# Two-layer conditioned backbone with neighborhood attention, S5 scan, GLU and attention

A Trainium2 kernel in Tile, and a series of changes to it. Each change is traced through the code, then its result is given.

The kernel splits activations and weights into a high and a low float32r part, and `mm3` adds three matmuls per tile in PSUM. `Stream` loads, splits and hands out weight pieces in the order of its `ws.add` calls, and `aform` and `bform` take them with `ws.get`. Generators such as `s5` and `na_head` run as background work: a cost model in `Clock` decides when `pump` advances them, `force` steps one until it is done and `drain` steps all to their end, and `Slots` counters limit how many steps hold buffers at once. Results that cross phases, among them `Ud`, `Yd`, `Bd`, `Gd` and `Vd`, pass through DRAM tiles. The schedule is manual, so each engine's instructions keep the order in which the code writes them, while semaphores and tile slots follow from the tracked reads and writes.

## The inputs

The reference program's inputs, by name, type and shape:

~~~text
x: float32 [1, 256, 2048]
c: float32 [1, 2048]
ctx: float32 [1, 256, 2048]
c_ctx: float32 [2048]
ada_w: float32 [2, 2048, 6144]
ada_b: float32 [2, 6144]
ln_g: float32 [2, 2048]
ln_b: float32 [2, 2048]
ev_w_in: float32 [1, 2048, 6144]
ev_w_out: float32 [1, 2048, 2048]
na_rpb: float32 [1, 8, 15, 31]
s5_a_re: float32 [1, 2, 64, 64]
s5_a_im: float32 [1, 2, 64, 64]
s5_log_dt: float32 [1, 2, 64]
s5_b_re: float32 [1, 2, 64, 64, 16]
s5_b_im: float32 [1, 2, 64, 64, 16]
s5_c_re: float32 [1, 2, 64, 16, 64]
s5_c_im: float32 [1, 2, 64, 16, 64]
s5_d: float32 [1, 1024]
s5_glu_w: float32 [1, 1024, 1024]
s5_glu_b: float32 [1, 1024]
od_w_in: float32 [1, 2048, 5120]
od_w_out: float32 [1, 2048, 2048]
q_norm_g: float32 [1, 128]
k_norm_g: float32 [1, 128]
~~~

## The kernel

This version passes the check below. Parts that the changes do not touch are left out, as marked.

~~~python
import math
from contextlib import ExitStack
import numpy as np
import concourse.bass as bass
import concourse.tile as tile
from concourse import mybir
from concourse._compat import with_exitstack
from concourse.masks import make_identity
import concourse._compat as _compat
def _warn_once_fixed(msg, *args, **kwargs):
    kwargs.pop("level", None)
    pass
_compat.warn_once_per_call_stack = _warn_once_fixed
_compat.log.warn_once_per_call_stack = _warn_once_fixed
try:
    import concourse.bass as _b
    _b.log.warn_once_per_call_stack = _warn_once_fixed
except Exception:
    pass
F32 = mybir.dt.float32
F32R = mybir.dt.float32r
I32 = mybir.dt.int32
AF = mybir.ActivationFunctionType
OP = mybir.AluOpType
AX = mybir.AxisListType
P = 128
D = 2048
T = 256
NT = 512
KT = D // P
HD = 128
SCALE = HD ** -0.5
ALPHA = 4.0 ** 0.25
EV_IN = 6144
OD_IN = 5120
NAH = 8
G = 64
GH = 32
Q = 8
NC_ = NT // Q
LN_EPS = 1e-6
RMS_EPS = 1e-6
def dram(t, offset, ap):
    return bass.AP(tensor=t.tensor, offset=t.offset + offset, ap=ap)
class Clock:
    def __init__(self):
        self.t = {"pe": 0.0, "dve": 0.0, "act": 0.0, "dma": 0.0}
        self.last = ("pe", 0.0)
        self.ready = 0.0
    def now(self):
        return self.t["pe"]
    def add(self, e, cost):
        if e == "pe":
            self.t[e] += cost
        else:
            le, lt = self.last
            self.t[e] = max(self.t[e], self.t["pe"], lt if le != e else 0.0) + cost
        self.last = (e, self.t[e])
        self.ready = max(self.ready, self.t[e])
    def dma(self, words):
        self.t["dma"] = max(self.t["dma"], self.t["pe"]) + words * 4 / 300e3
        self.ready = max(self.ready, self.last[1] + 2.5, self.t["dma"] + 2.5)
def _free(ap):
    n = 1
    for d in ap.shape[1:]:
        n *= d
    return n
class Timed:
    def __init__(self, eng, kind, clock):
        self.eng, self.kind, self.clock = eng, kind, clock
# ... lines 71 to 98 left out
def backbone(ctx: ExitStack, tc: tile.TileContext, A, out):
    nc = tc.nc
    clock = Clock()
    V, S, PE = Timed(nc.vector, "dve", clock), Timed(nc.scalar, "act", clock), Timed(nc.tensor, "pe", clock)
    GP, SY = Timed(nc.gpsimd, "dma", clock), Timed(nc.sync, "dma", clock)
    const = ctx.enter_context(tc.tile_pool(name="const", bufs=1))
    small = ctx.enter_context(tc.tile_pool(name="small", bufs=3))
    wpool = ctx.enter_context(tc.tile_pool(name="wpool", bufs=3))
    bigp = ctx.enter_context(tc.tile_pool(name="bigp", bufs=1))
    mm = ctx.enter_context(tc.tile_pool(name="mm", bufs=2, space=bass.MemoryType.PSUM))
    bb = ctx.enter_context(tc.tile_pool(name="bb", bufs=6, space=bass.MemoryType.PSUM))
    dr = ctx.enter_context(tc.tile_pool(name="dr", bufs=1, space=bass.MemoryType.DRAM))
    ctx.enter_context(tc.manual_schedule())
    def bank():
        return bb.tile([P, 512], F32, name="b")
    def mbank():
        return mm.tile([P, 512], F32, name="m")
    def act(o, i, f=AF.Copy, **kw):
        return S.activation(o, i, f, **kw)
    ident = const.tile([P, P], F32, name="ident")
    make_identity(nc, ident)
    big_h = bigp.tile([P, KT, NT], F32R, name="big_h")
    big_l = bigp.tile([P, KT, NT], F32R, name="big_l")
    tabs = const.tile([P, 320], F32, name="tabs")
# ... lines 123 to 127 left out
    vrow = const.tile([nrow, P], F32, name="vrow")
# ... lines 129 to 133 left out
    vcol = const.tile([P, nrow], F32, name="vcol")
    V.tensor_copy(vcol, pv[:, :nrow])
    cst = const.tile([P, KT, 32], F32, name="cst")
    V.memset(cst, 0.0)
    cth = small.tile([P, 32], F32, name="cth")
    act(cth, vcol[:, 0:32], AF.Tanh, scale=0.5)
    chf = small.tile([P, 32], F32, name="chf")
# ... lines 141 to 144 left out
    oh4 = const.tile([4, 4, 32], F32, name="oh4")
    for j in range(4):
        V.tensor_copy(oh4[:, j], ident[:4, j:j + 1].to_broadcast([4, 32]))
    mod = [const.tile([P, 2, 2, KT], F32, name=f"mod{l}") for l in range(2)]
    class Stream:
        PIECE = 1024
        def __init__(self):
            self.jobs, self.raw, self.hi, self.tl = [], {}, {}, {}
            self.i = self.nl = self.nh = self.ns = 0
            self.q = SY
        def add(self, w, ld, k0, nk, c0, ncol):
            n = self.PIECE // ncol
            for k in range(k0, k0 + nk, n):
                self.jobs.append((w, ld, k, min(n, k0 + nk - k), c0, ncol))
        def load(self):
            w, ld, k0, nk, c0, ncol = self.jobs[self.nl]
            r = wpool.tile([P, self.PIECE], F32, name="wraw", bufs=4)
            self.q.dma_start(r[:, :nk * ncol].rearrange("p (k n) -> p k n", k=nk),
                         dram(w, k0 * P * ld + c0, [[ld, P], [P * ld, nk], [1, ncol]]))
            self.raw[self.nl] = r
            self.nl += 1
        def high(self):
            _, _, _, nk, _, ncol = self.jobs[self.nh]
            h = wpool.tile([P, self.PIECE], F32R, name="whi", bufs=4)
            act(h[:, :nk * ncol], self.raw[self.nh][:, :nk * ncol])
            self.hi[self.nh] = h
            self.nh += 1
        def low(self):
            _, _, _, nk, _, ncol = self.jobs[self.ns]
            n = nk * ncol
            r, h = self.raw.pop(self.ns), self.hi.pop(self.ns)
            l = wpool.tile([P, self.PIECE], F32R, name="wlo", bufs=3)
            V.tensor_sub(l[:, :n], r[:, :n], h[:, :n])
            self.tl[self.ns] = (h[:, :n].rearrange("p (k n) -> p k n", k=nk),
                                l[:, :n].rearrange("p (k n) -> p k n", k=nk))
            self.ns += 1
# ... lines 181 to 193 left out
        def get(self):
            self.fill()
            self.i += 1
            return self.tl.pop(self.i - 1)
    ws = Stream()
    W_IN, W_OUT, W_GLU = A["ev_w_in"], A["ev_w_out"], A["s5_glu_w"]
    X_IN, X_OUT = A["od_w_in"], A["od_w_out"]
    bg = []
    def background(g):
        bg.append([g, clock.now()])
        return bg[-1]
    def force(b, done=lambda: False):
        while b in bg and not done():
            clock.t["pe"] = max(clock.t["pe"], b[1])
            step(b)
    LEAD = 2.0
    def due(hint):
        if hint == "dve":
            return clock.t["dve"] - LEAD
        return clock.ready + 0.2
    def step(b):
        clock.ready = clock.now()
        clock.last = ("pe", clock.now())
        try:
            b[1] = due(next(b[0]))
        except StopIteration:
            bg.remove(b)
    def pump():
        more = True
        while more:
            more = False
            for b in list(bg):
                if b[1] <= clock.now():
                    step(b)
                    more = True
    def drain():
        while bg:
            b = min(bg, key=lambda b: b[1])
            clock.t["pe"] = max(clock.t["pe"], b[1])
            step(b)
    def seq(*gens):
        for g in gens:
            yield from g
    def mm3(ps, wh, wl, xh, xl, start, stop):
        PE.matmul(ps, wh, xh, start=start, stop=False)
        PE.matmul(ps, wh, xl, start=False, stop=False)
        PE.matmul(ps, wl, xh, start=False, stop=stop)
    def aform(t0, n, nk=KT, xh=None, xl=None):
        xh, xl = (big_h, big_l) if xh is None else (xh, xl)
        ps = mbank()
        for k in range(nk):
            if k % 8 == 0:
                wh, wl = ws.get()
            mm3(ps[:, :n], wh[:, k % 8, :], wl[:, k % 8, :], xh[:, k, t0:t0 + n], xl[:, k, t0:t0 + n],
                k == 0, k == nk - 1)
            if k % 2 == 1:
                pump()
        return ps
    def bform(t0, korder=tuple(range(KT))):
        ps = mbank().rearrange("p (t n) -> p t n", t=2)
        for a in range(4):
            wh, wl = ws.get()
            for t in range(2):
                c = t0 + t * P
# ... lines 258 to 269 left out
    def ada_columns(l, s, ps, row, n, base):
        for q in range(n // P):
            PE.transpose(ps[:, q * P:(q + 1) * P], row[:, q * P:(q + 1) * P], ident)
    def rsqrt(y, v, n, tmp):
        yi = y.bitcast(I32)
        V.tensor_scalar(yi, v.bitcast(I32), 1, None, op0=OP.logical_shift_right)
        V.tensor_scalar(yi, yi, -1.0, float(0x5F3759DF), op0=OP.mult, op1=OP.add)
        for _ in range(4):
            V.tensor_mul(tmp, y, y)
            V.scalar_tensor_tensor(tmp, tmp, -0.5, v, op0=OP.mult, op1=OP.mult)
            V.scalar_tensor_tensor(y, tmp, 1.5, y, op0=OP.add, op1=OP.mult)
    NA_ACC = 6
    UB = 4 * 1024
    for b in range(8):
        for c in (0, 512):
            ws.add(W_IN, EV_IN, 2 * b, 2, UB + c, min(512, NA_ACC * P - c))
    for m in range(NA_ACC, 8):
        ws.add(W_IN, EV_IN, 0, KT, UB + m * P, P)
    for m in range(8):
        ws.add(W_IN, EV_IN, 0, KT, 5 * 1024 + m * P, P)
    for m in range(8):
        ws.add(W_IN, EV_IN, 0, KT, 3 * 1024 + m * P, P)
    for m in range(8):
        ws.add(W_IN, EV_IN, 0, KT, 2 * 1024 + m * P, P)
    for m in range(8):
        ws.add(W_GLU, 1024, 0, 8, m * P, P)
    for h in range(NAH):
        for s in range(2):
            ws.add(W_IN, EV_IN, 0, KT, s * 1024 + h * P, P)
    for half in range(2):
        for n in range(8):
            for ko in (1, 0):
                ws.add(W_OUT, D, ko * 8, 8, n * 256, 256)
    for half in range(2):
        for n in range(4):
            for ko in (0, 1):
                ws.add(X_IN, OD_IN, ko * 8, 8, 2048 + n * 256, 256)
    for hp in range(8):
        for ko in (0, 1):
            ws.add(X_IN, OD_IN, ko * 8, 8, hp * 256, 256)
        for hh in range(2):
            ws.add(X_IN, OD_IN, 0, KT, 3072 + (2 * hp + hh) * P, P)
    for n in range(8):
        for ko in (0, 1):
            ws.add(X_OUT, D, ko * 8, 8, n * 256, 256)
    Ud = dr.tile([1024, 512], F32, name="Ud")
    Yd = [dr.tile([P, 512], F32, name=f"Yd{m}") for m in range(8)]
    Bd = [dr.tile([P, 512], F32, name=f"Bd{m}") for m in range(8)]
    Gd = [dr.tile([P, 512], F32, name=f"Gd{m}") for m in range(8)]
    Vd = [dr.tile([P, 512], F32, name=f"Vd{m}") for m in range(8)]
    Nd = dr.tile([2, P, D], F32, name="Nd")
    Rd = dr.tile([NAH * 7, 64, 64], F32, name="Rd")
    class Slots:
        def __init__(self, n):
            self.n = n
        def take(self):
            while not self.n:
                clock.ready = clock.now() + 0.5
                yield
            self.n -= 1
        def give(self):
            self.n += 1
    def several(fs, width):
        live, fs = [], list(fs)
        while fs or live:
            while fs and len(live) < width:
                live.append([fs.pop(0), clock.t["dve"] - LEAD])
            b = min(live, key=lambda b: b[1])
            if b[1] <= clock.now():
                clock.ready = clock.now()
                clock.last = ("pe", clock.now())
                try:
                    b[1] = due(next(b[0]))
                except StopIteration:
                    live.remove(b)
            if live:
                b = min(live, key=lambda b: b[1])
            clock.ready = max(clock.now(), b[1])
            yield
    CG = math.sqrt(2.0 / math.pi)
    T5 = {}
    def s5_params(sp, pp):
        l8 = sp.tile([P, 2, 2, G], F32, name="l8")
        pe_t = sp.tile([P, 10, 2, G], F32, name="pe_t")
        bbar = sp.tile([P, 2, G + 1, 16], F32, name="bbar")
        cc = sp.tile([P, 2, G, 16], F32, name="cc")
        dcol = sp.tile([32, G], F32, name="dcol")
        zk = sp.tile([32, 8, 16], F32, name="zk")
        T5.update(l8=l8, pe_t=pe_t, bbar=bbar, cc=cc, dcol=dcol, zk=zk)
        ldt = pp.tile([P, G], F32, name="ldt")
        for k in range(2):
            GP.dma_start(ldt[64 * k:64 * k + 64], dram(A["s5_log_dt"], k * G, [[0, 64], [1, G]]))
        an = pp.tile([G, 2, 2, 64], F32, name="an")
        for s, nm in enumerate(("s5_a_re", "s5_a_im")):
            GP.dma_start(an[:, s], dram(A[nm], 0, [[64, G], [G * 64, 2], [1, 64]]))
        dn = pp.tile([G, 16], F32, name="dn")
# ... lines 366 to 369 left out
        def load_nat(nm):
            t = pp.tile([G, 2048], F32, name="nat")
            if "_b_" in nm:
                GP.dma_start(t.rearrange("g (k n) -> g k n", k=2),
                             dram(A[nm], 0, [[1024, G], [G * 1024, 2], [1, 1024]]))
            else:
                for k in range(2):
                    GP.dma_start(t.rearrange("g (c k p) -> g c k p", c=16, k=2)[:, :, k],
                                 dram(A[nm], k * G * 1024, [[1024, G], [64, 16], [1, 64]]))
            nat[nm] = t
        def params(nm):
            t = nat.pop(nm)
            for c8 in range(2):
                p = mbank()
                for c_ in range(8):
                    c = c8 * 8 + c_
                    src = t[:, c::16] if "_b_" in nm else t[:, c * P:(c + 1) * P]
                    PE.transpose(p[:, c_ * G:(c_ + 1) * G], src, ident[:G, :G])
                act(dst[nm][:, :, c8 * 8:c8 * 8 + 8], p.rearrange("p (c g) -> p g c", c=8))
# ... lines 389 to 394 left out
        am = pp.tile([P, 2, G], F32, name="am")
# ... lines 396 to 407 left out
        def tl(nm):
            if nm not in names:
                names[nm] = pp.tile([P, G], F32, name="d_" + nm)
            return names[nm]
        def ts(o, i, a, b=None, op0=OP.mult, op1=OP.add):
            if b is None:
                V.tensor_scalar(o, i, a, None, op0=op0)
            else:
                V.tensor_scalar(o, i, a, b, op0=op0, op1=op1)
        MAGIC = 12582912.0
# ... lines 418 to 471 left out
        pw = pp.tile([P, 10, 2, G], F32, name="pw")
# ... lines 473 to 476 left out
        den, nr, f = tl("t0"), tl("t1"), pp.tile([P, 2, G], F32, name="f")
# ... lines 478 to 492 left out
        tp4 = pp.tile([P, 4, G], F32, name="tp4")
# ... lines 494 to 519 left out
        tb = pp.tile([P, G, 16], F32, name="tb")
# ... lines 521 to 534 left out
    def s5():
        l8, pe_t, bbar, cc, dcol, zk = (T5[n] for n in ("l8", "pe_t", "bbar", "cc", "dcol", "zk"))
        sp = s5p.enter_context(tc.tile_pool(name="sp", bufs=1, side="right", reuse_waits="tile"))
        St = sp.tile([P, NC_ + 1, 2, G], F32, name="St")
        V.memset(St[:, 0], 0.0)
        sub = ExitStack()
        def subpool(nm):
            sub.close()
            return sub.enter_context(tc.tile_pool(name=nm, bufs=1, side="right", reuse_waits="tile"))
        dp = subpool("s5d")
        pd_t = dp.tile([P, 8, 2, G], F32, name="pd_t")
        V.tensor_copy(pd_t[:64], pe_t[:64, 7::-1])
        V.tensor_copy(pd_t[64:], pe_t[64:, 9:1:-1])
        def load_u(pool, bt):
            u = pool.tile([P, 4, NC_], F32, name="ub", bufs=4)
            SY.dma_start(u, dram(Ud, bt * 4 * 16 * 512, [[64, P], [16 * 512, 4], [1, 64]]))
            return u
        def revj(a):
            return a.rearrange("p (b j) -> p b j", b=2)[:, :, ::-1]
        q_dd, q_dT = Slots(3), Slots(2)
        def drive(bt):
            gs = slice(4 * bt, 4 * bt + 4)
            yield from q_dd.take()
            U = load_u(dp, bt)
            d = dp.tile([P, 2, 4, 16, Q], F32, name="dd", bufs=3)
            t = dp.tile([P, 4, 16, Q], F32, name="dt_")
            b_ = [bbar[:, s, gs, :, None].to_broadcast([P, 4, 16, Q]) for s in range(2)]
            p_ = [pd_t[:, :, s, gs].rearrange("p i g -> p g i")[:, :, None, :].to_broadcast([P, 4, 16, Q])
                  for s in range(2)]
            V.tensor_mul(d[:, 0], b_[0], p_[0])
            V.tensor_mul(t, b_[1], p_[1])
            V.tensor_sub(d[:, 0], d[:, 0], t)
            V.tensor_mul(d[:, 1], b_[0], p_[1])
            V.tensor_mul(t, b_[1], p_[0])
            V.tensor_add(d[:, 1], d[:, 1], t)
            yield
            yield from q_dT.take()
            ps = [bank(), bank()]
            for g in range(4):
                for s in range(2):
                    o = ps[g // 2].rearrange("p (g s n) -> p g s n", g=2, s=2)[:, g % 2, s]
                    PE.transpose(o, d[:, s, g].rearrange("p c i -> p (c i)"), ident)
            dT = dp.tile([P, 4, 2, P], F32, name="dT", bufs=2)
            for i in range(2):
                act(dT[:, 2 * i:2 * i + 2].rearrange("p g s n -> p (g s n)"), ps[i])
            q_dd.give()
            yield
            pw_ = bank().rearrange("p (g s j) -> p g s j", g=4, s=2)
            for g in range(4):
                for s in range(2):
                    PE.matmul(pw_[:64, g, s], dT[:, g, s, :64], U[:, g], start=True, stop=True)
                    PE.matmul(pw_[64:, g, s].rearrange("p (b j) -> p b j", b=2), dT[:, g, s, 64:],
                              revj(U[:, g]), start=True, stop=True)
            act(St[:, 1:, :, gs].rearrange("p j s g -> p g s j"), pw_)
            q_dT.give()
            yield
        yield from several((drive(bt) for bt in range(16)), 4)
        cp = subpool("s5c")
        for j in range(NC_):
            t1 = cp.tile([P, 2, G], F32, name="sc1", bufs=2)
            t2 = cp.tile([P, 2, G], F32, name="sc2", bufs=2)
# ... lines 596 to 598 left out
            V.tensor_add(St[:, j + 1], t1, t2)
            yield "dve" if j + 1 < NC_ else None
        for b in range(2):
            sv = St[64:, 32 * b:32 * b + 32]
            tmp = cp.tile([P, 16, 2, G], F32, name="rtmp")
            act(tmp[64:], sv[:, :16])
            act(sv[:, :16], sv[:, 31:15:-1])
            act(sv[:, 16:], tmp[64:, ::-1])
            yield
        kpl = subpool("s5k")
        q_e, q_kp, q_tt, q_ys = Slots(2), Slots(2), Slots(3), Slots(2)
        def outp(bt):
            gs = slice(4 * bt, 4 * bt + 4)
            yield from q_e.take()
            U = load_u(kpl, bt)
            e = kpl.tile([P, 2, 4, 10, 16], F32, name="ee", bufs=2)
            t = kpl.tile([P, 4, 10, 16], F32, name="et")
            c_ = [cc[:, s, gs, None, :].to_broadcast([P, 4, 10, 16]) for s in range(2)]
# ... lines 617 to 624 left out
            di = kpl.tile([32, 4, 32], F32, name="di", bufs=2)
            V.tensor_mul(di, ident[:32, None, :32].to_broadcast([32, 4, 32]),
                         dcol[:, gs, None].to_broadcast([32, 4, 32]))
            yield
            yield from q_kp.take()
            k0 = bank()[:, :P]
            k1 = bank()[:, :P]
            bf = bbar.rearrange("p s g c -> p s (g c)")
            for g in range(4):
                PE.matmul(k0[32 * g:32 * g + 32], di[:, g], zk.rearrange("p m c -> p (m c)"),
                          start=True, stop=False, tile_position=(0, 32 * g))
            for s in range(2):
                for g in range(4):
                    c0 = (4 * bt + g) * 16
                    PE.matmul(k0[32 * g:32 * g + 32], bf[:64, s, c0:c0 + 32],
                              e[:64, s, g, 0:8].rearrange("p m c -> p (m c)"),
                              start=False, stop=s == 1, tile_position=(0, 32 * g))
                for g in range(4):
                    c0 = (4 * bt + g) * 16
                    PE.matmul(k1[32 * g:32 * g + 32], bf[64:, s, c0:c0 + 32],
                              e[64:, s, g, 2:10].rearrange("p m c -> p (m c)"),
                              start=s == 0, stop=s == 1, tile_position=(64, 32 * g))
            kp = kpl.tile([P, 240], F32, name="kp", bufs=2)
            act(kp[:, 112:], k0)
            act(kp[:, :112], k1[:, :112])
            V.tensor_add(kp[:, 112:128], kp[:, 112:128], k1[:, 112:])
            py = bank()[:, :256].rearrange("p (g j) -> p g j", g=4)
            for g in range(4):
                for s in range(2):
                    PE.matmul(py[:, g], e[:, s, g, 1:9].rearrange("p m c -> p (m c)"), St[:, :NC_, s, 4 * bt + g],
                              start=(g == 0 and s == 0), stop=False, skip_group_check=True)
            q_e.give()
            yield
            yield from q_tt.take()
            tt = kpl.tile([P, 4, P], F32, name="tt", bufs=3)
            for g in range(4):
                SY.dma_start(tt[:, g], bass.AP(tensor=kp.tensor, offset=kp.offset + 32 * g * 240 + 112,
                                               ap=[[240, 16], [-16, 8], [1, P]]))
            q_kp.give()
            yield
            yield from q_ys.take()
            for g in range(4):
                PE.matmul(py[:, g], tt[:, g], U[:, g], start=False, stop=True, skip_group_check=True)
            ys = kpl.tile([P, 4, NC_], F32, name="ys", bufs=2)
            yt = kpl.tile([P, 4, NC_], F32, name="yt", bufs=2)
            act(ys, py)
            act(yt, py, AF.Square)
            V.tensor_scalar(yt, yt, 0.044715, 1.0, op0=OP.mult, op1=OP.add)
            V.tensor_mul(yt, yt, ys)
            q_tt.give()
            yield
            act(yt, yt, AF.Tanh, scale=CG)
            act(ys, ys, scale=0.5)
            V.scalar_tensor_tensor(ys, yt, 1.0, ys, op0=OP.add, op1=OP.mult)
            yield
            for g in range(4):
                GP.dma_start(dram(Yd[bt // 2], ((bt % 2) * 4 + g) * 16 * 512, [[64, 8], [512, 16], [1, 64]]), ys[:, g])
            q_ys.give()
            yield
        yield from several((outp(bt) for bt in range(16)), 4)
        sub.close()
    s5t = ExitStack()
    tb5 = s5t.enter_context(tc.tile_pool(name="tb5", bufs=1))
    pp5 = ExitStack()
    pp = pp5.enter_context(tc.tile_pool(name="pp5", bufs=1))
    with tc.tile_pool(name="st", bufs=1, side="right", reuse_waits="tile") as st:
        NB, BK, BC = 8, 2, 256
        xs, ap_, when = {}, {}, {}
        b4 = {}
        def load_x(b):
            t = st.tile([P, 4, BC], F32, name="xs", bufs=2)
            for i, a in enumerate((A["ctx"], A["x"])):
                SY.dma_start(t[:, 2 * i:2 * i + 2, :],
                             dram(a, b * BC, [[D, P], [P * D, 2], [1, BC]]))
            xs[b] = t
        def load_ada(n):
# ... lines 701 to 703 left out
            if kq == 0:
                load_x(b)
                b4[b] = st.tile([4, P], F32, name="b4", bufs=2)
                for s in range(2):
                    GP.dma_start(b4[b][2 * s:2 * s + 2], dram(adb, s * D + b * BC, [[P, 2], [1, P]]))
            t = st.tile([P, 4, 2, BC], F32, name="adp", bufs=4)
            clock.ready = 0.0
            for s in range(2):
                SY.dma_start(t[:, :, s, :], dram(adw, kq * 4 * P * 3 * D + s * D + b * BC,
                                                 [[3 * D, P], [P * 3 * D, 4], [1, BC]]))
            ap_[n], when[n] = t, clock.ready
# ... lines 715 to 733 left out
        def ada_done(b):
            ps = apsum.pop(b)
            row = st.tile([P, P], F32, name="arow")
            act(row, ps[:, :P])
            pt = mbank()
            PE.transpose(pt[:, :P], row, ident)
            ptv = pt[:, :P].rearrange("p (s h v) -> p s v h", s=2, h=2)[:, :, 0:2]
            V.tensor_copy(mod[0][:, 0, :, 2 * b:2 * b + 2], ptv[:, 0])
            V.tensor_scalar(mod[0][:, 1, :, 2 * b:2 * b + 2], ptv[:, 1], 1.0, None, op0=OP.add)
        def make_h(b):
            for kk in range(BK):
# ... lines 745 to 748 left out
                hf = st.tile([P, NT], F32, name="hf")
# ... lines 750 to 755 left out
        def first(b, i, wh, wl):
            ct = i % 4
            for k in range(BK):
                kt = BK * b + k
                mm3(acc[i], wh[:, k, ct * P:(ct + 1) * P], wl[:, k, ct * P:(ct + 1) * P],
                    big_h[:, kt, :], big_l[:, kt, :], kt == 0, kt == KT - 1)
        for n in range(4):
            load_ada(n)
        ws.q = GP
        for n in range(4):
            ada_piece(n)
        s5b = background(s5_params(tb5, pp))
        ws.fill()
        for b in range(NB):
            ada_done(b)
            make_h(b)
            for i in range(NA_ACC):
                if i % 2 == 0:
                    ada_piece(4 * (b + 1) + i // 2)
                if i % 4 == 0:
                    w = ws.get()
                first(b, i, *w)
                pump()
            ada_piece(4 * (b + 1) + 3)
        ws.q = SY
    force(s5b)
    pp5.close()
    ph1 = ExitStack()
    Ad = [dr.tile([2, D], F32, name=f"Ad{l}") for l in range(2)]
    uvp = ExitStack()
    uev = uvp.enter_context(tc.tile_pool(name="uev", bufs=2, side="right", reuse_waits="tile"))
    def u_out(m, ps):
        up = uev.tile([P, Q, NC_], F32, name="up")
        act(up, ps.rearrange("p (j i) -> p i j", i=Q))
        GP.dma_start(Ud[m * P:(m + 1) * P, :], up.rearrange("p i j -> p (i j)"))
    for m in range(NA_ACC):
        u_out(m, acc[m])
    for m in range(NA_ACC, 8):
        u_out(m, aform(0, NT))
    uvp.close()
    clock.t["pe"] = max(clock.t.values())
    ev = ph1.enter_context(tc.tile_pool(name="ev", bufs=1, side="right", reuse_waits="tile"))
    def twosilu(o, ps):
        th = ev.tile([P, NT], F32, name="th")
        act(th[:, :ps.shape[1]], ps, AF.Tanh, scale=0.5)
        V.scalar_tensor_tensor(o, th[:, :ps.shape[1]], 1.0, ps, op0=OP.add, op1=OP.mult)
    s5p = ExitStack()
    background(s5())
    for m in range(24):
        ps = aform(0, NT)
        gt = ev.tile([P, NT], F32, name="gt")
        if m < 16:
            twosilu(gt, ps)
        else:
            act(gt, ps)
        GP.dma_start((Bd + Gd + Vd)[m], gt)
    drain()
    s5p.close()
    s5t.close()
    ph1.close()
    ap2 = ctx.enter_context(tc.tile_pool(name="ap2", bufs=2, reuse_waits="tile"))
    ada_have = set()
    def ada_quad(l, s):
        bt = ap2.tile([4, 2, 256], F32, name="abias", bufs=1)
        GP.dma_start(bt, dram(adb, l * 3 * D + s * D, [[256, 4], [1024, 2], [1, 256]]))
        ps = bank()
        tiles, when = {}, {}
        def load(n):
            if n < 2 * KT:
                k, i = divmod(n, 2)
                tiles[n] = ap2.tile([P, 1024], F32, name="aw", bufs=3)
                clock.ready = 0.0
                SY.dma_start(tiles[n], dram(adw, (l * D + k * P) * 3 * D + s * D + i * 1024, [[3 * D, P], [1, 1024]]))
                when[n] = clock.ready
        load(0)
        load(1)
        for n in range(2 * KT):
            k, i = divmod(n, 2)
            load(n + 2)
            clock.ready = when[n]
            yield
            t = tiles.pop(n)
            for j in range(4):
                PE.matmul(ps[32 * j:32 * j + 32, i * 256:i * 256 + 256], cst[:, k, :], t[:, j * 256:j * 256 + 256],
                          start=n == 0, stop=False, tile_position=(0, 32 * j), skip_group_check=True)
        for j in range(4):
            PE.matmul(ps[32 * j:32 * j + 32], oh4[:, j], bt.rearrange("j i n -> j (i n)"), start=False, stop=True,
                      tile_position=(0, 32 * j), skip_group_check=True)
        if s == 2:
            row = ap2.tile([P, 512], F32, name="arow2", bufs=1)
            act(row, ps)
            yield
            for j in range(4):
                SY.dma_start(dram(Ad[l], j * 256, [[D, 2], [1024, 2], [1, 256]]),
                             row[32 * j:32 * j + 2].rearrange("p (i n) -> p i n", i=2))
            yield
        else:
            row = ap2.tile([P, 512], F32, name="arow2", bufs=1)
            act(row, ps)
            yield
            pt = bank()
            for q in range(4):
                PE.transpose(pt[:, q * P:(q + 1) * P], row[:, q * P:(q + 1) * P], ident)
            ptv = pt.rearrange("p (i q j v) -> p i q j v", i=2, q=2, j=4)
            for v in range(2):
                for i in range(2):
                    V.tensor_scalar(mod[l][:, s, v, 8 * i:8 * i + 8].rearrange("p (j q) -> p q j", j=4),
                                    ptv[:, i, :, :, v], float(s), None, op0=OP.add)
            yield
        ada_have.add((l, s))
    adab = background(seq(ada_quad(0, 2), ada_quad(1, 0), ada_quad(1, 1)))
    zs = ExitStack()
    gbp = zs.enter_context(tc.tile_pool(name="gbp", bufs=1, side="right", reuse_waits="tile"))
    gb = gbp.tile([P, 8, NT], F32, name="gb")
    def perm(a):
        return a.rearrange("p (i j) -> p j i", i=Q)
    with tc.tile_pool(name="glu", bufs=1, side="right", reuse_waits="tile") as gp:
        zf = gp.tile([P, 8, NT], F32, name="zf")
        zh = gp.tile([P, 8, NT], F32R, name="zh")
        zl = gp.tile([P, 8, NT], F32R, name="zl")
        for m in range(8):
            SY.dma_start(zf[:, m], Yd[m])
            act(zh[:, m].rearrange("p (j i) -> p j i", i=Q), perm(zf[:, m]))
            V.tensor_sub(*(a[:, m].rearrange("p (j i) -> p j i", i=Q) if a is not zf else perm(a[:, m]) for a in (zl, zf, zh)))
        gg = {}
        gbh = const.tile([P, 8], F32, name="gbh")
        V.tensor_scalar(gbh, vcol[:, 64:72], 0.5, None, op0=OP.mult)
        for m in range(8):
            gg[m] = gp.tile([P, NT], F32, name="gg", bufs=2)
            SY.dma_start(gg[m], Bd[m])
            ps = aform(0, NT, 8, zh, zl)
            th = gp.tile([P, NT], F32, name="gth")
            act(th, ps, AF.Tanh, scale=0.5, bias=gbh[:, m:m + 1])
            V.scalar_tensor_tensor(th, th, 1.0, gg[m], op0=OP.add, op1=OP.mult)
            V.tensor_mul(gb[:, m].rearrange("p (j i) -> p j i", i=Q), th.rearrange("p (j i) -> p j i", i=Q), perm(zf[:, m]))
    ph2 = ExitStack()
    zap = zs.enter_context(tc.tile_pool(name="zap", bufs=1, side="right", reuse_waits="tile"))
    za = zap.tile([P, NAH, NT], F32, name="za")
    att = ph2.enter_context(tc.tile_pool(name="att", bufs=1, side="right", reuse_waits="tile"))
    zpad = att.tile([56, P], F32, name="zpad")
    V.memset(zpad, 0.0)
    GP.dma_start(zpad[:, 48:79], dram(A["na_rpb"], 4 * 31, [[15 * 31, NAH], [31, 7], [1, 31]]))
    GP.dma_start(Rd, bass.AP(tensor=zpad.tensor, offset=zpad.offset + 63, ap=[[P, 56], [-1, 64], [1, 64]]))
    def load_bias(h):
        t = att.tile([P, 2, T], F32, name="bias", bufs=1)
        for qt in range(2):
            for r in range(2):
                SY.dma_start(t[64 * r:64 * r + 64, qt].rearrange("p (k c) -> p k c", k=4),
                             dram(Rd, (h * 7 + 3 - 2 * qt - r) * 4096, [[64, 64], [4096, 4], [1, 64]]))
        return t
    def hilo(o, ps, n=512, bufs=1):
        h = att.tile([P, 512], F32R, name=o + "h", bufs=bufs)
        l = att.tile([P, 512], F32R, name=o + "l", bufs=bufs)
        act(h[:, :n], ps)
        V.tensor_sub(l[:, :n], ps, h[:, :n])
        return h, l
    def softmax_pt(pt, n, name):
        h = att.tile([P, 512], F32R, name=name + "h", bufs=1)
        l = att.tile([P, 512], F32R, name=name + "l", bufs=1)
        act(h, pt)
        V.tensor_sub(l, pt, h)
        return h.rearrange("p (k q) -> p k q", k=2), l.rearrange("p (k q) -> p k q", k=2)
    def na_head(h, q, k):
        (qh, ql), (kh, kl) = q, k
        bias = load_bias(h)
        gl = att.tile([P, NT], F32, name="gl")
        SY.dma_start(gl, Gd[h])
        vT = att.tile([P, NT], F32, name="vT")
        SY.dma_start(vT, Vd[h])
        yield
        pv_ = bank()
        for t in range(4):
            PE.transpose(pv_[:, t * P:(t + 1) * P], vT[:, t * P:(t + 1) * P], ident)
        vh, vl = hilo("v", pv_, bufs=1)
        yield
        V.tensor_add(bias.rearrange("p t (k c) -> p t k c", k=4), bias.rearrange("p t (k c) -> p t k c", k=4),
# ... lines 932 to 941 left out
        pr = att.tile([P, 2, NT], F32, name="pr")
        pr2 = att.tile([P, 2, T], F32, name="pr2")
        mx = att.tile([P, 4], F32, name="mx", bufs=2)
        sm = att.tile([P, 4], F32, name="sm", bufs=2)
# ... lines 946 to 955 left out
        for t in range(2):
            act(pr2[:, t], pc[:, t], AF.Exp, bias=mx[:, 2 + t:3 + t], scale=SCALE, accum_out=sm[:, 2 + t:3 + t])
        V.reciprocal(sm, sm)
        for t in range(2):
# ... lines 960 to 988 left out
    def gate_bcast(l, v, dst):
        SY.dma_start(dst, dram(Ad[l], v * D, [[0, P], [1, D]]))
    scored = set()
    prev = None
    for h in range(NAH):
        ps = aform(0, NT)
        force(prev, lambda: h - 1 in scored)
        q = hilo("q", ps)
        k = hilo("k", aform(0, NT))
        force(prev)
        prev = background(na_head(h, q, k))
    force(prev)
    ph2.close()
    for hf in range(2):
        c = slice(hf * T, hf * T + T)
        for kt in range(8, 16):
            act(big_h[:, kt, c], gb[:, kt - 8, c], scale=0.25)
            V.scalar_tensor_tensor(big_l[:, kt, c], gb[:, kt - 8, c], 0.25, big_h[:, kt, c], op0=OP.mult, op1=OP.subtract)
        for kt in range(8):
            act(big_h[:, kt, c], za[:, kt, c], scale=0.5)
            V.scalar_tensor_tensor(big_l[:, kt, c], za[:, kt, c], 0.5, big_h[:, kt, c], op0=OP.mult, op1=OP.subtract)
    zs.close()
    ph3 = ExitStack()
    op = ph3.enter_context(tc.tile_pool(name="op", bufs=1, side="right", reuse_waits="tile"))
    gate = op.tile([P, 2, D], F32, name="gate0")
# ... lines 1014 to 1016 left out
    def norm_stats(tt_, st_, mv, n):
        for t in range(2):
            V.bn_aggr(mv[:, t], st_[:, t])
        ve = small.tile([P, 2], F32, name="ve")
        rs = small.tile([P, 2], F32, name="rs")
        tm = small.tile([P, 2], F32, name="tm")
        V.tensor_scalar(ve, mv[:, :, 1], LN_EPS, None, op0=OP.add)
        rsqrt(rs, ve, 2, tm)
        return rs
    def layer0_half(hf):
        src = (A["ctx"], A["x"])[hf]
        v = 1 - hf
        t = op.tile([P, 2, D], F32, name="t0", bufs=2)
        st_ = op.tile([P, 2, 8, 6], F32, name="st0", bufs=2)
        for n in range(8):
            cs = slice(n * 256, n * 256 + 256)
            xp = op.tile([P, 2, 256], F32, name="xp", bufs=2)
            GP.dma_start(xp, dram(src, n * 256, [[D, P], [P * D, 2], [1, 256]]))
            ps = bform(hf * T, tuple(range(8, 16)) + tuple(range(8)))
            V.tensor_mul(t[:, :, cs], ps, gate[:, v, None, cs].to_broadcast([P, 2, 256]))
# ... lines 1037 to 1040 left out
    def norm_h1(hf, t, st_):
        v = 1 - hf
        mv = op.tile([P, 2, 2], F32, name="mv", bufs=2)
# ... lines 1044 to 1049 left out
        for k2 in range(8):
# ... lines 1051 to 1055 left out
            hx = op.tile([P, 2, T], F32, name="hx", bufs=2)
            for k_ in range(2):
                kt = 2 * k2 + k_
                act(hx[:, k_], p[:, k_].rearrange("p t n -> p (t n)"), AF.Identity, scale=a1[:, v, kt:kt + 1],
                    bias=b1[:, v, kt:kt + 1])
            c = slice(hf * T, hf * T + T)
# ... lines 1062 to 1066 left out
    a1 = const.tile([P, 2, KT], F32, name="a1")
    b1 = const.tile([P, 2, KT], F32, name="b1")
# ... lines 1069 to 1080 left out
    l1 = ph4.enter_context(tc.tile_pool(name="l1", bufs=1, side="right", reuse_waits="tile"))
    kTh = l1.tile([P, 4, NT], F32R, name="kTh")
    kTl = l1.tile([P, 4, NT], F32R, name="kTl")
    vh = l1.tile([P, 4, 512], F32R, name="vh")
    vl = l1.tile([P, 4, 512], F32R, name="vl")
    grows = l1.tile([P, 2, P], F32, name="grows")
    for i, nm in enumerate(("q_norm_g", "k_norm_g")):
        SY.dma_start(grows[:, i], dram(A[nm], 0, [[0, P], [1, P]]))
    rc = l1.tile([P, 2, 2, P], F32, name="rc")
    rs_ = l1.tile([P, 2, 2, P], F32, name="rs_")
# ... lines 1091 to 1096 left out
    ph5 = ExitStack()
    w1 = ph5.enter_context(tc.tile_pool(name="w1", bufs=2, side="right", reuse_waits="tile"))
    def rms(ps4):
        sq = w1.tile([P, 2, 2, P], F32, name="sq", bufs=1).rearrange("p a b d -> p (a b) d")
        act(sq, ps4, AF.Square)
        ss = w1.tile([P, 4], F32, name="ss")
        V.tensor_reduce(ss, sq, axis=AX.X, op=OP.add)
        V.tensor_scalar(ss, ss, 1.0 / HD, RMS_EPS, op0=OP.mult, op1=OP.add)
        r = w1.tile([P, 4], F32, name="rr")
        tm = w1.tile([P, 4], F32, name="rt")
        rsqrt(r, ss, 4, tm)
        return r
    def rope(o, x, i):
        tb = w1.tile([P, 2, 2, P], F32, name="sq", bufs=1)
        for t in range(2):
            c = rc[:, i, t, None, :].to_broadcast([P, 2, P])
            V.tensor_mul(o[:, t], x[:, t], c)
            sw = x[:, t].rearrange("p h (a d) -> p h a d", a=2)[:, :, ::-1]
            V.tensor_mul(tb[:, t].rearrange("p h (a d) -> p h a d", a=2), sw,
                         rs_[:, i, t, None, :].rearrange("p h (a d) -> p h a d", a=2).to_broadcast([P, 2, 2, 64]))
        V.tensor_add(o, o, tb)
    def k_done(hf, n, ps):
        p4 = ps.rearrange("p t (h d) -> p (t h) d", h=2)
        r = rms(p4)
        kn = w1.tile([P, 4, P], F32, name="kn")
        V.tensor_mul(kn, p4, r[:, :, None].to_broadcast([P, 4, P]))
        kf = w1.tile([P, 2, 2, P], F32, name="kf")
        if hf == 0:
            V.tensor_mul(kf.rearrange("p t h d -> p (t h) d"), kn, grows[:, 1, None, :].to_broadcast([P, 4, P]))
        else:
            rope(kf, kn.rearrange("p (t h) d -> p t h d", t=2), 1)
        yield
        p = bank()
        for h in range(2):
            for t_ in range(2):
                PE.transpose(p[:, h * T + t_ * P:h * T + (t_ + 1) * P], kf[:, t_, h], ident)
        o = slice(hf * T, hf * T + T)
        pv2 = p.rearrange("p (h t) -> p h t", h=2)
# ... lines 1135 to 1137 left out
    for hf in range(2):
        for n in range(4):
            ps = bform(hf * T)
            if n < 2:
                background(k_done(hf, n, ps))
                pump()
            else:
                o = slice((n - 2) * 256, (n - 1) * 256)
                act(vh[:, 2 * hf:2 * hf + 2, o], ps)
# ... lines 1147 to 1149 left out
    w1 = ph4.enter_context(tc.tile_pool(name="w2", bufs=2, side="right", reuse_waits="tile"))
    background(ada_quad(1, 2))
    def l1_pair(hp, qp, gl):
# ... lines 1153 to 1157 left out
        qh = w1.tile([P, 512], F32R, name="qh", bufs=1)
        ql = w1.tile([P, 512], F32R, name="ql", bufs=1)
# ... lines 1160 to 1163 left out
        def head(h):
# ... lines 1165 to 1171 left out
            pr = w1.tile([P, 2, NT], F32, name="pr1")
            mx = w1.tile([P, 2], F32, name="mx1")
            sm = w1.tile([P, 2], F32, name="sm1")
# ... lines 1175 to 1185 left out
            for kk in range(2):
# ... lines 1187 to 1191 left out
                ph = w1.tile([P, 2, T], F32R, name=f"ph{kk}")
                pl_ = w1.tile([P, 2, T], F32R, name=f"pl{kk}")
# ... lines 1194 to 1203 left out
            zt = w1.tile([P, T], F32, name="zt", bufs=1)
# ... lines 1205 to 1211 left out
    for hp in range(8):
        ps = bform(T)
        r = rms(ps.rearrange("p t (h d) -> p (t h) d", h=2))
        qs = w1.tile([P, 4], F32, name="qs")
        V.tensor_scalar(qs, r, SCALE, None, op0=OP.mult)
        force(prev, lambda: hp - 1 in taken)
        qf = w1.tile([P, 2, 2, P], F32, name="qf", bufs=1)
        rope(qf, ps.rearrange("p t (h d) -> p t h d", h=2), 0)
        gl = []
        for h in range(2):
            pg = aform(T, T)[:, :T]
            th = w1.tile([P, T], F32, name="th1", bufs=1)
            act(th, pg, AF.Tanh, scale=0.5)
            g_ = w1.tile([P, T], F32, name=f"gl1{h}")
# ... lines 1226 to 1231 left out
    with tc.tile_pool(name="fin", bufs=1, side="right", reuse_waits="tile") as fp:
        gate1 = fp.tile([P, D], F32, name="gate1")
        gate_bcast(1, 0, gate1)
        t = fp.tile([P, 2, D], F32, name="t1")
        st_ = fp.tile([P, 2, 8, 6], F32, name="st1")
        for n in range(8):
            cs = slice(n * 256, n * 256 + 256)
            xp = fp.tile([P, 2, 256], F32, name="xp1", bufs=2)
            GP.dma_start(xp, dram(Nd, n * 256, [[D, P], [P * D, 2], [1, 256]]))
            gbr = fp.tile([P, 2, 256], F32, name="gbr", bufs=2)
# ... lines 1242 to 1250 left out
        gf = fp.tile([P, 2, D], F32, name="gf")
        GP.dma_start(gf[:, 0], dram(A["ln_g"], D, [[0, P], [1, D]]))
        GP.dma_start(gf[:, 1], dram(A["ln_b"], D, [[0, P], [1, D]]))
        mv = fp.tile([P, 2, 2], F32, name="mv1")
# ... lines 1255 to 1263 left out
_INS = ["x", "c", "ctx", "c_ctx", "ada_w", "ada_b", "ln_g", "ln_b", "ev_w_in", "ev_w_out", "na_rpb",
        "s5_a_re", "s5_a_im", "s5_log_dt", "s5_b_re", "s5_b_im", "s5_c_re", "s5_c_im", "s5_d",
        "s5_glu_w", "s5_glu_b", "od_w_in", "od_w_out", "q_norm_g", "k_norm_g"]
_OUTS = [((1, 256, 2048), "float32")]
# ... lines 1268 to 1279 left out
def kernel(**inputs):
# ... lines 1281 to 1284 left out
    for name in _INS:
        a = np.ascontiguousarray(inputs[name])
        arrays[f"in_{name}_dram"] = a
        args[name] = nc.dram_tensor(f"in_{name}_dram", a.shape, mybir.dt.from_np(a.dtype), kind="ExternalInput").ap()
    a = _constants()
    arrays["in_consts_dram"] = a
    args["consts"] = nc.dram_tensor("in_consts_dram", a.shape, F32, kind="ExternalInput").ap()
    (shape, dtype), = _OUTS
    out = nc.dram_tensor("out_0_dram", shape, mybir.dt.from_np(np.dtype(dtype)), kind="ExternalOutput").ap()
# ... lines 1294 to 1298 left out
~~~

## The check

Each version is built for the chip and then run in the instruction-level simulator with its race detector on. The run must end, and the outputs must be finite and agree with the reference within bounds. A version can fail by a data race (a PSUM bank conflict among them), a semaphore race, a deadlock, NaN or inf, wrong values, a read of memory that it has not written, or a refusal by the build. The simulator fills memory that was never written with NaN and refuses most reads of bytes that still belong to an earlier tile. Tile gives a tile its slot at its first write; tiles of one tag take their slots in the order in which the code first writes them, while other ready work may be reordered; a deadlock over slots is found when the kernel is built.

## Change 1, to the kernel above

~~~diff
--- before.py
+++ after.py
@@ -887,7 +887,7 @@
             th = gp.tile([P, NT], F32, name="gth")
             act(th, ps, AF.Tanh, scale=0.5, bias=gbh[:, m:m + 1])
             V.scalar_tensor_tensor(th, th, 1.0, gg[m], op0=OP.add, op1=OP.mult)
-            V.tensor_mul(gb[:, m].rearrange("p (j i) -> p j i", i=Q), th.rearrange("p (j i) -> p j i", i=Q), perm(zf[:, m]))
+            V.tensor_mul(gb[:, m], th, zf[:, m])
     ph2 = ExitStack()
     zap = zs.enter_context(tc.tile_pool(name="zap", bufs=1, side="right", reuse_waits="tile"))
     za = zap.tile([P, NAH, NT], F32, name="za")
@@ -1097,7 +1097,7 @@
     ph5 = ExitStack()
     w1 = ph5.enter_context(tc.tile_pool(name="w1", bufs=2, side="right", reuse_waits="tile"))
     def rms(ps4):
-        sq = w1.tile([P, 2, 2, P], F32, name="sq", bufs=1).rearrange("p a b d -> p (a b) d")
+        sq = w1.tile([P, 4, P], F32, name="sq", bufs=1)
         act(sq, ps4, AF.Square)
         ss = w1.tile([P, 4], F32, name="ss")
         V.tensor_reduce(ss, sq, axis=AX.X, op=OP.add)
~~~

The GLU loop now computes `gb[:, m]` from `th` and `zf[:, m]` with no rearranged views, and `rms` allocates its `sq` tile directly as `[P, 4, P]`. Two things are to be checked: whether `th`, `zf[:, m]` and the later readers of `gb` agree on column order, and whether the `sq` tiles of `rms` and `rope` fit the one slot they share.

`ys` reaches `Yd` through `[[64, 8], [512, 16], [1, 64]]`, so `zf[:, m]` holds step `i` of chunk `j` at column 64i + j. The lines that fill `zh` and `zl` read `perm(...)` of it and write through `"p (j i) -> p j i"`, so these two hold that step at column 8j + i. `aform(0, NT, 8, zh, zl)` keeps those columns, and `gg[m]` comes from `Bd[m]`, which stores an `aform` over `big_h` without rearrangement. `th` is therefore in 8j + i order.

The new product pairs equal column numbers of `th` and `zf[:, m]`. 8j + i equals 64i + j only where j = 9i, which is 8 of 512 columns. In the other 504 one token's gate multiplies another token's value, and `big_h[:, kt, c]` then takes `gb[:, kt - 8, c]` as it stands.

`[P, 4, P]` in `rms` and `[P, 2, 2, P]` in `rope` are both 512 floats, 2048 bytes per partition, and `V.tensor_reduce` is written before `rope` asks for the slot. That place holds; the mixed columns in `gb` make the output wrong.

Verdict: it gives wrong values.

Result: the version gave wrong values.

~~~text
output 0 (1, 256, 2048): relative error 1.166e+00 (under 2e-2 is asked for); farthest at (0, 222, 1993): 8.775044441223145 for -7.639769554138184
~~~

## Change 2, to the kernel above

~~~diff
--- before.py
+++ after.py
@@ -666,19 +666,10 @@
             for g in range(4):
                 PE.matmul(py[:, g], tt[:, g], U[:, g], start=False, stop=True, skip_group_check=True)
             ys = kpl.tile([P, 4, NC_], F32, name="ys", bufs=2)
-            yt = kpl.tile([P, 4, NC_], F32, name="yt", bufs=2)
             act(ys, py)
-            act(yt, py, AF.Square)
-            V.tensor_scalar(yt, yt, 0.044715, 1.0, op0=OP.mult, op1=OP.add)
-            V.tensor_mul(yt, yt, ys)
             q_tt.give()
             yield
-            act(yt, yt, AF.Tanh, scale=CG)
-            act(ys, ys, scale=0.5)
-            V.scalar_tensor_tensor(ys, yt, 1.0, ys, op0=OP.add, op1=OP.mult)
-            yield
-            for g in range(4):
-                GP.dma_start(dram(Yd[bt // 2], ((bt % 2) * 4 + g) * 16 * 512, [[64, 8], [512, 16], [1, 64]]), ys[:, g])
+            SY.dma_start(dram(Yd[bt // 2], (bt % 2) * 256, [[512, P], [1, 256]]), ys.rearrange("p g j -> p (g j)"))
             q_ys.give()
             yield
         yield from several((outp(bt) for bt in range(16)), 4)
@@ -864,6 +855,7 @@
             yield
         ada_have.add((l, s))
     adab = background(seq(ada_quad(0, 2), ada_quad(1, 0), ada_quad(1, 1)))
+    CG = math.sqrt(2.0 / math.pi)
     zs = ExitStack()
     gbp = zs.enter_context(tc.tile_pool(name="gbp", bufs=1, side="right", reuse_waits="tile"))
     gb = gbp.tile([P, 8, NT], F32, name="gb")
~~~

In `outp` the `yt` arithmetic and the final combination into `ys` are removed, `ys` is stored to `Yd` by one `SY` DMA with a new address pattern, and `CG` is defined again before the GLU block. Two things are to be checked: whether the rows and columns written to `Yd` are those the load of `zf` expects, and whether the GELU is applied between `py` and `zf`.

The matmuls into `py` take `e[:, s, g, 1:9].rearrange("p m c -> p (m c)")`, so partition 16i + c of `ys` holds step `i` of channel `c`. Let k = 4(bt % 2) + g be the group within `Yd[bt // 2]`. `zf[:, m]` needs that value at row 16k + c, and `perm` needs it at column 64i + j; the removed store put it there. The new pattern `[[512, P], [1, 256]]` sends partition 16i + c to row 16i + c, and its offset `(bt % 2) * 256` plus 64g + j gives column 64k + j. Step and group are exchanged, so only the 8 of 64 blocks with i = k land in place. Every element is still written once, so nothing unwritten is read.

After `act(ys, py)` nothing changes `ys` before the store. The GLU block copies `zf` into `zh` and `zl` and multiplies by `perm(zf[:, m])`; it never reads `CG`. The GELU is gone.

The missing GELU is met first, on the value before it is stored, and the exchange follows at the store. Neither raises a refusal, so both end as wrong output values.

Verdict: it gives wrong values.

Result: the version gave wrong values.

~~~text
output 0 (1, 256, 2048): relative error 1.072e+00 (under 2e-2 is asked for); farthest at (0, 254, 1993): 9.847860336303711 for -5.4455084800720215
~~~

## Change 3, to the kernel above

~~~diff
--- before.py
+++ after.py
@@ -279,6 +279,7 @@
             V.scalar_tensor_tensor(tmp, tmp, -0.5, v, op0=OP.mult, op1=OP.mult)
             V.scalar_tensor_tensor(y, tmp, 1.5, y, op0=OP.add, op1=OP.mult)
     NA_ACC = 6
+    NKS = 5
     UB = 4 * 1024
     for b in range(8):
         for c in (0, 512):
@@ -316,6 +317,7 @@
     Yd = [dr.tile([P, 512], F32, name=f"Yd{m}") for m in range(8)]
     Bd = [dr.tile([P, 512], F32, name=f"Bd{m}") for m in range(8)]
     Gd = [dr.tile([P, 512], F32, name=f"Gd{m}") for m in range(8)]
+    Kd = [dr.tile([P, 512], F32, name=f"Kd{m}") for m in range(NKS)]
     Vd = [dr.tile([P, 512], F32, name=f"Vd{m}") for m in range(8)]
     Nd = dr.tile([2, P, D], F32, name="Nd")
     Rd = dr.tile([NAH * 7, 64, 64], F32, name="Rd")
@@ -555,7 +557,6 @@
         def drive(bt):
             gs = slice(4 * bt, 4 * bt + 4)
             yield from q_dd.take()
-            U = load_u(dp, bt)
             d = dp.tile([P, 2, 4, 16, Q], F32, name="dd", bufs=3)
             t = dp.tile([P, 4, 16, Q], F32, name="dt_")
             b_ = [bbar[:, s, gs, :, None].to_broadcast([P, 4, 16, Q]) for s in range(2)]
@@ -569,6 +570,7 @@
             V.tensor_add(d[:, 1], d[:, 1], t)
             yield
             yield from q_dT.take()
+            U = load_u(dp, bt)
             ps = [bank(), bank()]
             for g in range(4):
                 for s in range(2):
@@ -588,7 +590,7 @@
             act(St[:, 1:, :, gs].rearrange("p j s g -> p g s j"), pw_)
             q_dT.give()
             yield
-        yield from several((drive(bt) for bt in range(16)), 4)
+        yield from several((drive(bt) for bt in range(16)), 6)
         cp = subpool("s5c")
         for j in range(NC_):
             t1 = cp.tile([P, 2, G], F32, name="sc1", bufs=2)
@@ -606,11 +608,10 @@
             act(sv[:, 16:], tmp[64:, ::-1])
             yield
         kpl = subpool("s5k")
-        q_e, q_kp, q_tt, q_ys = Slots(2), Slots(2), Slots(3), Slots(2)
+        q_e, q_kp, q_py, q_tt, q_ys = Slots(2), Slots(2), Slots(4), Slots(3), Slots(2)
         def outp(bt):
             gs = slice(4 * bt, 4 * bt + 4)
             yield from q_e.take()
-            U = load_u(kpl, bt)
             e = kpl.tile([P, 2, 4, 10, 16], F32, name="ee", bufs=2)
             t = kpl.tile([P, 4, 10, 16], F32, name="et")
             c_ = [cc[:, s, gs, None, :].to_broadcast([P, 4, 10, 16]) for s in range(2)]
@@ -627,6 +628,7 @@
                          dcol[:, gs, None].to_broadcast([32, 4, 32]))
             yield
             yield from q_kp.take()
+            yield from q_py.take()
             k0 = bank()[:, :P]
             k1 = bank()[:, :P]
             bf = bbar.rearrange("p s g c -> p s (g c)")
@@ -656,6 +658,7 @@
             q_e.give()
             yield
             yield from q_tt.take()
+            U = load_u(kpl, bt)
             tt = kpl.tile([P, 4, P], F32, name="tt", bufs=3)
             for g in range(4):
                 SY.dma_start(tt[:, g], bass.AP(tensor=kp.tensor, offset=kp.offset + 32 * g * 240 + 112,
@@ -672,16 +675,17 @@
             V.tensor_scalar(yt, yt, 0.044715, 1.0, op0=OP.mult, op1=OP.add)
             V.tensor_mul(yt, yt, ys)
             q_tt.give()
+            q_py.give()
             yield
             act(yt, yt, AF.Tanh, scale=CG)
             act(ys, ys, scale=0.5)
             V.scalar_tensor_tensor(ys, yt, 1.0, ys, op0=OP.add, op1=OP.mult)
             yield
             for g in range(4):
-                GP.dma_start(dram(Yd[bt // 2], ((bt % 2) * 4 + g) * 16 * 512, [[64, 8], [512, 16], [1, 64]]), ys[:, g])
+                SY.dma_start(dram(Yd[bt // 2], ((bt % 2) * 4 + g) * 16 * 512, [[64, 8], [512, 16], [1, 64]]), ys[:, g])
             q_ys.give()
             yield
-        yield from several((outp(bt) for bt in range(16)), 4)
+        yield from several((outp(bt) for bt in range(16)), 8)
         sub.close()
     s5t = ExitStack()
     tb5 = s5t.enter_context(tc.tile_pool(name="tb5", bufs=1))
@@ -801,14 +805,14 @@
         V.scalar_tensor_tensor(o, th[:, :ps.shape[1]], 1.0, ps, op0=OP.add, op1=OP.mult)
     s5p = ExitStack()
     background(s5())
-    for m in range(24):
+    for m in range(24 + NKS):
         ps = aform(0, NT)
         gt = ev.tile([P, NT], F32, name="gt")
         if m < 16:
             twosilu(gt, ps)
         else:
             act(gt, ps)
-        GP.dma_start((Bd + Gd + Vd)[m], gt)
+        GP.dma_start((Bd + Gd + Vd + Kd)[m], gt)
     drain()
     s5p.close()
     s5t.close()
@@ -991,10 +995,16 @@
     scored = set()
     prev = None
     for h in range(NAH):
+        if h < NKS:
+            kf = att.tile([P, NT], F32, name="kf0")
+            SY.dma_start(kf, Kd[h])
         ps = aform(0, NT)
         force(prev, lambda: h - 1 in scored)
         q = hilo("q", ps)
-        k = hilo("k", aform(0, NT))
+        if h < NKS:
+            k = hilo("k", kf)
+        else:
+            k = hilo("k", aform(0, NT))
         force(prev)
         prev = background(na_head(h, q, k))
     force(prev)
~~~

The `s5` loop gains `NKS` passes stored to `Kd` for the first heads' keys, `U` loads later, `several` runs wider, `q_py` is added, and `Yd` stores use `SY`. Two things are to be checked: whether the four `ub` buffers cover every live `U` at those widths, and whether the order of `ws.add` jobs matches the order in which the `aform` calls consume them.

In `drive` the load of `U` now follows `q_dT.take()`, a counter of 2, and the matmuls on `U[:, g]` are written before `q_dT.give()`. In `outp` it follows `q_tt.take()`, a counter of 3, and the last read is written before `q_tt.give()`. At widths 6 and 8 at most 2 and 3 tiles `U` still have reads to be written, and four `ub` buffers cover them.

`get` pops by a rising index, so pieces come in `ws.add` order. An `aform` over `KT` = 16 takes 2 pieces. The first 24 passes use the jobs up to `2 * 1024 + m * P`. The five new passes take 10 more pieces: the 8 of `W_GLU` and head 0's query pair. `Kd[0]` to `Kd[3]` are thus products with GLU weights, and `Kd[4]` with query weights.

The GLU loop's 8 calls then take head pieces. Of 32 head pieces 22 remain, and the head loop asks for 5 × 2 + 3 × 4 = 22. All are 128 columns wide, so no shape disagrees, and the GLU gates and the keys and queries of the first five heads are silently wrong.

Verdict: it gives wrong values.

Result: the version gave wrong values.

~~~text
output 0 (1, 256, 2048): relative error 1.254e+00 (under 2e-2 is asked for); farthest at (0, 37, 826): -9.948533058166504 for 5.932102680206299
~~~

## Change 4, to the kernel above

~~~diff
--- before.py
+++ after.py
@@ -279,6 +279,7 @@
             V.scalar_tensor_tensor(tmp, tmp, -0.5, v, op0=OP.mult, op1=OP.mult)
             V.scalar_tensor_tensor(y, tmp, 1.5, y, op0=OP.add, op1=OP.mult)
     NA_ACC = 6
+    NKS = 5
     UB = 4 * 1024
     for b in range(8):
         for c in (0, 512):
@@ -291,10 +292,12 @@
         ws.add(W_IN, EV_IN, 0, KT, 3 * 1024 + m * P, P)
     for m in range(8):
         ws.add(W_IN, EV_IN, 0, KT, 2 * 1024 + m * P, P)
+    for m in range(NKS):
+        ws.add(W_IN, EV_IN, 0, KT, 1024 + m * P, P)
     for m in range(8):
         ws.add(W_GLU, 1024, 0, 8, m * P, P)
     for h in range(NAH):
-        for s in range(2):
+        for s in range(1 if h < NKS else 2):
             ws.add(W_IN, EV_IN, 0, KT, s * 1024 + h * P, P)
     for half in range(2):
         for n in range(8):
@@ -316,6 +319,7 @@
     Yd = [dr.tile([P, 512], F32, name=f"Yd{m}") for m in range(8)]
     Bd = [dr.tile([P, 512], F32, name=f"Bd{m}") for m in range(8)]
     Gd = [dr.tile([P, 512], F32, name=f"Gd{m}") for m in range(8)]
+    Kd = [dr.tile([P, 512], F32, name=f"Kd{m}") for m in range(NKS)]
     Vd = [dr.tile([P, 512], F32, name=f"Vd{m}") for m in range(8)]
     Nd = dr.tile([2, P, D], F32, name="Nd")
     Rd = dr.tile([NAH * 7, 64, 64], F32, name="Rd")
@@ -678,7 +682,7 @@
             V.scalar_tensor_tensor(ys, yt, 1.0, ys, op0=OP.add, op1=OP.mult)
             yield
             for g in range(4):
-                GP.dma_start(dram(Yd[bt // 2], ((bt % 2) * 4 + g) * 16 * 512, [[64, 8], [512, 16], [1, 64]]), ys[:, g])
+                SY.dma_start(dram(Yd[bt // 2], ((bt % 2) * 4 + g) * 16 * 512, [[64, 8], [512, 16], [1, 64]]), ys[:, g])
             q_ys.give()
             yield
         yield from several((outp(bt) for bt in range(16)), 4)
@@ -801,14 +805,14 @@
         V.scalar_tensor_tensor(o, th[:, :ps.shape[1]], 1.0, ps, op0=OP.add, op1=OP.mult)
     s5p = ExitStack()
     background(s5())
-    for m in range(24):
+    for m in range(24 + NKS):
         ps = aform(0, NT)
         gt = ev.tile([P, NT], F32, name="gt")
         if m < 16:
             twosilu(gt, ps)
         else:
             act(gt, ps)
-        GP.dma_start((Bd + Gd + Vd)[m], gt)
+        GP.dma_start((Bd + Gd + Vd + Kd)[m], gt)
     drain()
     s5p.close()
     s5t.close()
@@ -991,10 +995,16 @@
     scored = set()
     prev = None
     for h in range(NAH):
+        if h < NKS:
+            kf = att.tile([P, NT], F32, name="kf0")
+            SY.dma_start(kf, Kd[h])
         ps = aform(0, NT)
         force(prev, lambda: h - 1 in scored)
         q = hilo("q", ps)
-        k = hilo("k", aform(0, NT))
+        if h < NKS:
+            k = hilo("k", kf)
+        else:
+            k = hilo("k", aform(0, NT))
         force(prev)
         prev = background(na_head(h, q, k))
     force(prev)
~~~

The key projections of the first `NKS` heads are computed in the `s5` loop, stored to `Kd` and reloaded as `kf0` for `hilo`, and the `Yd` stores move from `GP` to `SY`. Two things are to be checked: whether the `ws.add` order matches the new order of `aform` calls, and whether `Kd[h]` holds head `h`'s key projection in the layout `hilo` takes.

`get` pops by a rising index, so pieces come in `ws.add` order, and an `aform` over `KT` = 16 takes 2. The loop's 29 passes meet the jobs at `5 * 1024`, `3 * 1024`, `2 * 1024` and then `1024 + m * P` for five values of `m`. The GLU loop takes its 8 pieces. The head loop takes 5 × 2 + 3 × 4 = 22, and `range(1 if h < NKS else 2)` adds 5 × 2 + 3 × 4 = 22. The next `bform` starts on `W_OUT`.

Index 24 + h of `(Bd + Gd + Vd + Kd)` is `Kd[h]`, and m ≥ 16 selects the plain `act(gt, ps)`. The weight columns are head `h`'s keys, and `big_h` is not rewritten until after `ph2.close()`. `kf` is `[P, NT]` in F32, the shape of the `ps` that `hilo` took, and its load depends on the tracked store to `Kd[h]`.

The `Yd` stores keep their addresses. Four live generators hold at most four `ub` tiles, `q_tt` keeps at most three `tt` tiles live in three buffers, and `kf` is read by `hilo` before the next head loads it, so the reads that each of these loads on `SY` waits for are written earlier, and it cannot block a store those reads need. Both places hold.

Verdict: it passes the check.

Result: the version passed the check.
